# A change to a kernel

A Trainium2 kernel in raw Bass. Each change is traced through the code before it is run; then its result is given, and at the end why.

## The inputs

From the reference program:

~~~python
D_MODEL = 1024
BATCH = 1
SEQ = 256
DEPTH = 2
DEC_BATCH = 8
DEC_SEQ = 8
PAST_LEN = 2048
PAGE_SIZE = 128
A_HEADS = 4
A_DK = 128
A_DV = 128
CONV_W = 4
A_CONV_DIM = A_HEADS * (2 * A_DK + A_DV)
A_GATE = A_HEADS * A_DV
B_HEADS = 4
B_DK = 128
B_DV = 128
B_QK = B_HEADS * B_DK
B_VD = B_HEADS * B_DV
ROPE_BASE = 10000.0
CHUNK = 64
C_HD = 64
C_HEADS = D_MODEL // C_HD
C_DECAY_LORA = 64
C_AAA_LORA = 64
C_GATE_LORA = 128
RWKV_GN_EPS = 64e-5
MEM_LEN = 256
X_HEADS = 4
X_HD = D_MODEL // X_HEADS
X_DIM = X_HEADS * X_HD
N_GROUPS = 4
EXP_PER_GROUP = 8
TOP_K_IN_GROUP = 2
EXP_FF = 256
N_AB = (DEPTH + 1) // 2
N_C = DEPTH // 2
AB_IN = A_CONV_DIM + 2 * A_HEADS + A_GATE + 2 * B_QK + 2 * B_VD
AB_MIX = A_HEADS * A_DV + B_HEADS * B_DV
DEEPNORM_ALPHA = (2.0 * DEPTH) ** 0.25
DEEPNORM_BETA = (8.0 * DEPTH) ** -0.25
LN_EPS = 1e-5
RMS_EPS = 1e-6
kernel_name = 'hybrid_deltanet_retention_rwkv7_hmoe_step'
F32 = jnp.float32
~~~

The reference program's inputs, by name, type and shape:

~~~text
x_prompt: float32 [1, 256, 1024]
x_sample: float32 [8, 8, 1024]
mem_prompt: float32 [1, 256, 1024]
cache_mem_k: float32 [2, 8, 256, 4, 256]
cache_mem_v: float32 [2, 8, 256, 4, 256]
state_conv_a: float32 [1, 8, 3, 1536]
state_delta: float32 [1, 8, 4, 128, 128]
state_ret: float32 [1, 8, 4, 128, 128]
state_shift_c: float32 [1, 8, 1024]
state_wkv: float32 [1, 8, 16, 64, 64]
ab_w_in: float32 [1, 1024, 4104]
ab_conv_w: float32 [1, 4, 1536]
ab_a_log: float32 [1, 4]
ab_dt_bias: float32 [1, 4]
ab_norm_w: float32 [1, 128]
ab_w_out: float32 [1, 1024, 1024]
c_mu: float32 [1, 6, 1024]
c_w_r: float32 [1, 1024, 1024]
c_w_k: float32 [1, 1024, 1024]
c_w_v: float32 [1, 1024, 1024]
c_w0: float32 [1, 1024]
c_w_w1: float32 [1, 1024, 64]
c_w_w2: float32 [1, 64, 1024]
c_a0: float32 [1, 1024]
c_w_a1: float32 [1, 1024, 64]
c_w_a2: float32 [1, 64, 1024]
c_w_g1: float32 [1, 1024, 128]
c_w_g2: float32 [1, 128, 1024]
c_k_k: float32 [1, 1024]
c_k_a: float32 [1, 1024]
c_r_k: float32 [1, 16, 64]
c_ln_w: float32 [1, 1024]
c_ln_b: float32 [1, 1024]
c_w_out: float32 [1, 1024, 1024]
x_w_q: float32 [2, 1024, 1024]
x_w_k: float32 [2, 1024, 1024]
x_w_v: float32 [2, 1024, 1024]
x_w_o: float32 [2, 1024, 1024]
moe_w_grp: float32 [2, 1024, 4]
moe_b_grp: float32 [2, 4]
moe_w_exp: float32 [2, 4, 1024, 8]
moe_b_exp: float32 [2, 4, 8]
moe_w1: float32 [2, 4, 8, 1024, 256]
moe_w3: float32 [2, 4, 8, 1024, 256]
moe_w2: float32 [2, 4, 8, 256, 1024]
ln_w: float32 [2, 3, 1024]
ln_b: float32 [2, 3, 1024]
~~~

## The kernel

This version passes the check below. Parts that the changes do not touch are left out, as marked.

~~~python
import contextlib
import numpy as np
import concourse.bass as bass
from concourse import mybir
F32 = mybir.dt.float32
I32 = mybir.dt.int32
ALU = mybir.AluOpType
ACT = mybir.ActivationFunctionType
AX = mybir.AxisListType.X
D = 1024
KT = D // 128
SEQ, SEQS, STEPS = 256, 8, 8
SAMPLE = SEQS * STEPS
TOK = SEQ + SAMPLE
# ... lines 15 to 28 left out
PAST = 2048
def constants():
# ... lines 31 to 40 left out
    for s in (1, 2, 4, 8, 16, 32):
        same = i[:, None] // (2 * s) == i[None, :] // (2 * s)
        parts[f"level{s}"] = same & (i[:, None] // s % 2 == 1) & (i[None, :] // s % 2 == 0)
        parts[f"upper{s}"] = np.tile(parts[f"level{s}"][0:64, 0:64].T, (2, 1))
# ... lines 45 to 47 left out
    parts["ident_chunk"] = np.tile(np.eye(64), (2, 1))
    parts["pair"] = i[:, None] // 64 == i[None, :] // 64
    half = 64
    inv = np.float32(10000.0) ** (-np.linspace(0.0, 1.0, half, dtype=np.float32))
    pos = np.concatenate([np.arange(256), PAST + np.arange(64) % 8, np.zeros(64)]).astype(np.float32)
# ... lines 53 to 69 left out
    at, cols = {}, 0
# ... lines 71 to 73 left out
        at[name] = (cols, a.shape[1])
# ... lines 75 to 80 left out
    def up(self, by=1):
        self.sent += by
        return self.sem, by
    def at(self, n):
        return self.sem, self.base + n
class Kernel:
    def __init__(self, nc, ins, outs, at, stack):
        self.nc, self.ins, self.outs, self.at, self.stack = nc, ins, outs, at, stack
# ... lines 89 to 95 left out
    def phase(self, *names):
        got = [self.sem(n) for n in names]
        for s in got:
            s.base = s.sent
        with self.nc.Block() as block:
            yield (block, *got)
    def sb(self, stack, name, shape, dt=F32):
        self.uid += 1
        return stack.enter_context(self.nc.sbuf_tensor(f"{name}_{self.uid}", shape, dt))
    def const(self, name, rows=128):
        a, n = self.at[name]
        return self.cst[0:rows, a:a + n]
def chain(eng, sig):
    def link(ins):
        ins.then_inc(*sig.up())
        eng.wait_ge(sig.sem, sig.sent)
# ... lines 112 to 116 left out
def weight_chunks(K):
    I = K.ins
    chunks, first = [], {}
# ... lines 120 to 143 left out
    I = K.ins
    up = [(lambda s, j=j: s.rearrange("p (k j f) -> p k j f", k=KT, j=2)[:, :, j, :],
           I[w][layer, g, e].rearrange("(k p) f -> p k f", p=128)) for j, w in enumerate(("moe_w1", "moe_w3"))]
# ... lines 147 to 154 left out
def run_ahead(K, sp, first, full, counts):
    for n, count in enumerate(counts):
        sp.wait_ge(*full.at(count))
# ... lines 158 to 162 left out
def transpose_phase(K, groups):
    nc = K.nc
    with K.phase("tr_full", "tr_act", "tr_dve") as (block, full, by_act, by_dve):
# ... lines 166 to 170 left out
        def _(pe):
            for n, (srcs, dst) in enumerate(groups):
                if n >= 4:
                    pe.wait_ge(*(by_act if n % 2 == 0 else by_dve).at((n - 4) // 2 + 1))
                for j, s in enumerate(srcs):
                    last = nc.tensor.transpose(view(n)[:, j, :], s, K.const("ident")[0:s.shape[0], 0:s.shape[0]])
                last.then_inc(*full.up())
        @block.scalar
        def _(act):
            for n in range(0, len(groups), 2):
                act.wait_ge(*full.at(n + 1))
                nc.scalar.copy(groups[n][1], view(n)).then_inc(*by_act.up())
        @block.vector
        def _(dve):
            for n in range(1, len(groups), 2):
                dve.wait_ge(*full.at(n + 1))
                nc.vector.tensor_copy(groups[n][1], view(n)).then_inc(*by_dve.up())
def token_major_phase(K, first, n_chunks, xT, tiles, dest, stores=(), stored_later=None,
# ... lines 189 to 191 left out
    with K.phase("mm_full", "mm_act", "mm_dve", "stored", "aside_step") as (
# ... lines 193 to 207 left out
            def _(pool):
                aside(pool, scaled)
# ... lines 210 to 223 left out
        def _(act):
            for n in range(0, len(units), 2):
                act.wait_ge(*full.at(n + 1))
                g, t = units[n]
                nc.scalar.copy(dest(g, t), K.ps[n % 4][0:tiles[t][1], :]).then_inc(*by_act.up())
        @block.vector
        def _(dve):
            for n in range(1, len(units), 2):
                dve.wait_ge(*full.at(n + 1))
                g, t = units[n]
                nc.vector.tensor_copy(dest(g, t), K.ps[n % 4][0:tiles[t][1], :]).then_inc(*by_dve.up())
# ... lines 235 to 238 left out
        def _(sp):
            run_ahead(K, sp, first, full, [4 * (g + 1) for g in range(n_chunks)])
# ... lines 241 to 254 left out
        def _(act):
            for f in range(0, 4 * n_chunks, 2):
                act.wait_ge(*full.at(f + 1))
                for dst, src in dest(f, K.ps[f % 4]):
                    last = nc.scalar.copy(dst, src)
                last.then_inc(*by_act.up())
        @block.vector
        def _(dve):
            for f in range(1, 4 * n_chunks, 2):
                dve.wait_ge(*full.at(f + 1))
                for dst, src in dest(f, K.ps[f % 4]):
                    last = nc.vector.tensor_copy(dst, src)
                last.then_inc(*by_dve.up())
# ... lines 268 to 274 left out
def row_broadcast(ap, rows=128):
# ... lines 276 to 280 left out
        last = nc.vector.bn_stats(stats[0:rows, h, :], K.x[0:rows, t, h * 512:(h + 1) * 512])
# ... lines 282 to 297 left out
            def _(sp):
                sp.dma_start(lnw[:, :], row_broadcast(K.ins["ln_w"][layer, which])).then_inc(*rows_in.up(16))
                sp.dma_start(lnb[:, :], row_broadcast(K.ins["ln_b"][layer, which])).then_inc(*rows_in.up(16))
                run_ahead(K, sp, first, full, [TILES, TILES])
# ... lines 302 to 315 left out
            def _(act):
                for t in range(TILES):
                    act.wait_ge(*var.at(t + 1))
                    nc.scalar.activation(mv[0:ROWS[t], t, 2:3], mv[0:ROWS[t], t, 1:2], ACT.Sqrt).then_inc(*std.up())
# ... lines 320 to 353 left out
    nc, I, O = K.nc, K.ins, K.outs
# ... lines 355 to 372 left out
        def _(dve):
            nc.vector.memset(raw[:, :, 0:3], 0.0)
        @block.tensor
        def _(pe):
            pe.wait_ge(*loaded.at(48))
            for t in range(TILES):
                for k in range(KT):
                    last = nc.tensor.matmul(K.ps[4][0:ROWS[t], 8 * t:8 * t + 8], K.xT[:, k, cols_of(t)],
                                            wab[:, k, :], start=(k == 0), stop=(k == KT - 1))
            last.then_inc(*full.up())
# ... lines 383 to 419 left out
        def _(pe):
            for f, (srcs, dst) in enumerate(groups):
                last = nc.tensor.transpose(K.ps[f % 4][:, f // 4 * 24:f // 4 * 24 + 24], srcs[0],
                                           K.const("ident")[0:24, 0:24])
            last.then_inc(*full.up())
        @block.vector
        def _(dve):
            dve.wait_ge(*full.at(1))
            for f, (srcs, dst) in enumerate(groups):
                src = K.ps[f % 4][:, f // 4 * 24:f // 4 * 24 + 24].rearrange("p (a b j) -> p a b j", a=1, b=SEQS)
                nc.vector.tensor_copy(dst, src)
# ... lines 431 to 458 left out
            def _(pool):
                nc.gpsimd.tensor_copy(last3[:, :, 0:3], raw[:, :, SEQ:SEQ + 3])
                nc.gpsimd.tensor_copy(last3[:, :, 3:27].rearrange("p f (b j) -> p f b j", b=SEQS),
                                      samples[:, :, :, STEPS:STEPS + 3])
            @block.scalar
            def _(act):
                for f in range(12):
                    act.wait_ge(*conv.at(f + 1))
                    nc.scalar.activation(place(f), place(f), ACT.Silu)
# ... lines 468 to 476 left out
            def _(sp):
                sp.dma_start(O[4][0, 0], tail[0:3, :]).then_inc(*stored.up(16))
                sp.dma_start(O[9][0].rearrange("b j n -> (b j) n"), tail[3:27, :]).then_inc(*stored.up(16))
                sp.wait_ge(*stored.at(32))
            @block.gpsimd
            def _(pool):
                for n, (i, h) in enumerate(heads):
                    if n >= 2:
                        pool.wait_ge(*summed.at(n - 1))
                    nc.gpsimd.tensor_tensor(sq[:, n % 2, :], kq[:, i, h, :], kq[:, i, h, :], ALU.mult
                                            ).then_inc(*sqd.up())
            @block.tensor
            def _(pe):
                for n in range(8):
                    pe.wait_ge(*sqd.at(n + 1))
                    if n >= 2:
                        pe.wait_ge(*rooted.at(n - 1))
                    nc.tensor.matmul(K.ps[n % 2][:, 0:TOK], K.const("ones"), sq[:, n % 2, :], start=True, stop=True
                                     ).then_inc(*summed.up())
# ... lines 496 to 517 left out
def ab_rotary(K, st, qk, kq):
    nc = K.nc
    with contextlib.ExitStack() as tmp:
        t1 = K.sb(tmp, "t1", [128, 8, 64])
        t2 = K.sb(tmp, "t2", [128, 8, 64])
# ... lines 523 to 544 left out
def invert_phase(K, low, T, R, work, units, levels):
    nc = K.nc
    c, y = work
    with K.phase("inv_cut", "inv_y", "inv_yc", "inv_d", "inv_t", "inv_r") as (block, cut, ys, yc, ds, ts, rs):
        steps = [(s, n) for s in levels for n in range(len(units)) if s in units[n][2]]
        prior = {}
# ... lines 551 to 553 left out
        def _(pool):
            for m, (s, n) in enumerate(steps):
                i, rows, _ = units[n]
                if m >= 2:
                    pool.wait_ge(*ys.at(m - 1))
                mask = K.const(f"level{s}")[0:rows, 0:rows].unsqueeze(1).broadcast_to([rows, 4, rows])
                nc.gpsimd.tensor_tensor(c[0:rows, m % 2, :, 0:rows], low[0:rows, i, :, 0:rows], mask, ALU.mult
                                        ).then_inc(*cut.up())
        @block.tensor
        def _(pe):
            for m, (s, n) in enumerate(steps):
                i, rows, _ = units[n]
                b = m % 2
                pe.wait_ge(*cut.at(m + 1))
                if prior[m] >= 0:
                    pe.wait_ge(*ts.at(prior[m] + 1))
                    pe.wait_ge(*rs.at(prior[m] + 1))
                if m >= 2:
                    pe.wait_ge(*yc.at(m - 1))
# ... lines 573 to 575 left out
                last.then_inc(*ys.up())
                pe.wait_ge(*yc.at(m + 1))
                if m >= 2:
                    pe.wait_ge(*ts.at(m - 1))
                    pe.wait_ge(*rs.at(m - 1))
# ... lines 581 to 586 left out
                last.then_inc(*ds.up())
        @block.scalar
        def _(act):
            for m, (s, n) in enumerate(steps):
                i, rows, _ = units[n]
                act.wait_ge(*ys.at(m + 1))
                if m >= 2:
                    act.wait_ge(*ds.at(m - 1))
                nc.scalar.copy(y[0:rows, m % 2, :, 0:rows],
                               K.ps[m % 2][0:rows, 0:4 * rows].rearrange("p (h n) -> p h n", h=4)).then_inc(*yc.up())
        @block.vector
        def _(dve):
            for m, (s, n) in enumerate(steps):
                i, rows, _ = units[n]
                dve.wait_ge(*ds.at(m + 1))
# ... lines 602 to 605 left out
def first_level(K, low, T, R, units):
    nc = K.nc
    with K.phase("vector_step") as (block, step):
        @block.vector
        def _(dve):
            link = chain(dve, step)
            for i, rows, _ in units:
                d = T[0:rows, i, :, 0:rows]
                mask = K.const("level1")[0:rows, 0:rows].unsqueeze(1).broadcast_to([rows, 4, rows])
# ... lines 615 to 620 left out
def ab_scan(K, st, kq, v, kd, ab, o):
    nc, I, O = K.nc, K.ins, K.outs
    qkd = K.sb(st, "qkd", [128, TILES, 8, 128])
    R = K.sb(st, "R", [128, TILES, 4, 128])
# ... lines 625 to 630 left out
    with contextlib.ExitStack() as tmp:
# ... lines 632 to 639 left out
        T = K.sb(tmp, "T", [128, TILES, 4, 128])
# ... lines 641 to 645 left out
            def _(sp):
                sp.dma_start(arow[:, 0:4], row_broadcast(I["ab_a_log"][0])).then_inc(*loaded.up(16))
                sp.dma_start(arow[:, 4:8], row_broadcast(I["ab_dt_bias"][0])).then_inc(*loaded.up(16))
# ... lines 649 to 790 left out
    nc, I, O = K.nc, K.ins, K.outs
    with contextlib.ExitStack() as tmp:
        S = K.sb(tmp, "S", [128, 8, 128])
# ... lines 794 to 797 left out
def ab_chunk(K, n, kq, v, kd, qkd, R, egc, nbeg, total, o, S, vn, r_):
    nc, I, O = K.nc, K.ins, K.outs
    sample = n == 4
    t, off = (2, 0) if sample else (n // 2, 64 * (n % 2))
    sl = slice(off, off + 64)
    c = slice(AT[t] + off, AT[t] + off + 64)
    with contextlib.ExitStack() as tmp:
        if sample:
            ab_sample_states(K, tmp, kq)
        with K.phase("ks_full", "r_done", "vn_full", "vn_done", "o_full", "o_scaled", "o_done", "su_full",
# ... lines 808 to 810 left out
            def _(pe):
# ... lines 812 to 839 left out
                last.then_inc(*of.up())
# ... lines 841 to 847 left out
            def _(act):
                act.wait_ge(*vf.at(1))
                nc.scalar.copy(vn[sl, :, :], K.ps[3][sl, :].rearrange("p (h n) -> p h n", h=4)).then_inc(*vd.up())
# ... lines 851 to 856 left out
            def _(dve):
# ... lines 858 to 874 left out
                dve.wait_ge(*of.at(1))
# ... lines 876 to 886 left out
                def _(sp):
                    sp.wait_ge(*sd.at(1))
                    for q, i in ((0, 5), (1, 6)):
                        sp.dma_start(O[i][0, 0].rearrange("h k v -> k h v"), S[:, 4 * q:4 * q + 4, :]
                                     ).then_inc(*out.up(16))
                    sp.wait_ge(*out.at(32))
        if sample:
            ab_sample_update(K, tmp, kd, v, vn, total)
def ab_sample_states(K, tmp, kq):
    nc, I = K.nc, K.ins
    K.byst = K.sb(tmp, "byst", [128, 8, 2, SAMPLE])
    K.state = K.sb(tmp, "state", [128, 2, SEQS, 128])
    with K.phase("st_in0", "st_in1", "st_full", "st_done") as (block, in0, in1, full, done):
        ins = (in0, in1)
        @block.sync
        def _(sp):
            for h in range(8):
                if h >= 2:
                    sp.wait_ge(*full.at(h - 1))
                src = I["state_delta" if h < 4 else "state_ret"][0, :, h % 4].rearrange("b k v -> k b v")
                sp.dma_start(K.state[:, h % 2, :, :], src).then_inc(*ins[h % 2].up(16))
        @block.tensor
        def _(pe):
            for h in range(8):
# ... lines 911 to 913 left out
                bank = K.ps[h % 2][:, 0:2 * SAMPLE].rearrange("p (i c) -> p i c", i=2)
# ... lines 915 to 920 left out
        def _(act):
            for h in range(8):
                act.wait_ge(*full.at(h + 1))
                nc.scalar.copy(K.byst[:, h, :, :], K.ps[h % 2][:, 0:2 * SAMPLE].rearrange("p (i c) -> p i c", i=2)
                               ).then_inc(*done.up())
def ab_sample_update(K, tmp, kd, v, vn, total):
    nc, I, O = K.nc, K.ins, K.outs
# ... lines 928 to 979 left out
    nc, I = K.nc, K.ins
# ... lines 981 to 988 left out
            def _(sp):
                for t in range(TILES):
                    sp.dma_start(gate[0:ROWS[t], t, :], K.scratch["gate"][cols_of(t), :]).then_inc(*loaded.up(16))
                sp.dma_start(nw[:, :], row_broadcast(I["ab_norm_w"][0])).then_inc(*loaded.up(16))
# ... lines 993 to 1036 left out
    K.caches_in = [[K.sem(f"{n}_in{i}") for i in range(CACHES)] for n in ("keys", "values")]
# ... lines 1038 to 1056 left out
    nc, I, O = K.nc, K.ins, K.outs
# ... lines 1058 to 1062 left out
            def _(act):
                act.dma_start(mem[:, :, :], I["mem_prompt"][0].rearrange("(t p) n -> p t n", p=128)
                              ).then_inc(*loaded.up(16))
                act.wait_ge(*loaded.at(16))
# ... lines 1067 to 1084 left out
def attend_prompt(K, layer, qT, kT, v, oT, caches, stored):
    nc = K.nc
    with contextlib.ExitStack() as tmp:
# ... lines 1088 to 1093 left out
            def _(sp):
                for b in range(CACHES):
                    for which in range(2):
                        load_cache(K, sp, layer, b, which, caches, K.caches_in[which])
            @block.gpsimd
            def _(pool):
                nc.gpsimd.memset(qT[:, :, TOK:WIDE], 0.0)
# ... lines 1101 to 1121 left out
            def _(act):
                for n in range(8):
                    act.wait_ge(*maxed.at(n + 1))
                    nc.scalar.activation(p[:, n, :], K.ps[n][:, 0:MEM], ACT.Exp,
                                         scale=XSCALE, bias=col[:, 1, n:n + 1], accum_out=col[:, 2, n:n + 1]
                                         ).then_inc(*exped.up())
        transpose_phase(K, [([p[:, 4 * q + j, m * 128:(m + 1) * 128] for j in range(4)],
                             pT[:, m, 4 * q:4 * q + 4, :]) for m in range(2) for q in range(2)])
        with K.phase("mm_full", "mm_act") as (block, full, by_act):
            @block.sync
            def _(sp):
                sp.wait_ge(*stored.at(32))
# ... lines 1134 to 1144 left out
            def _(act):
                for f in range(KT):
                    act.wait_ge(*full.at(f + 1))
                    nc.scalar.copy(oT[:, f, 0:SEQ], K.ps[f % 4][:, 0:SEQ]).then_inc(*by_act.up())
def attend_samples(K, layer, qT, oT, caches):
    nc = K.nc
    kc, vc = caches
    with contextlib.ExitStack() as tmp:
# ... lines 1153 to 1158 left out
        with K.phase("kt_full", "kt_act", "kt_dve", "sc_full", "max_done", "exp_done", "p_done", "pt_full",
# ... lines 1160 to 1165 left out
            def _(sp):
                for b in range(CACHES, SEQS + 2):
# ... lines 1168 to 1170 left out
                    if b - 2 >= CACHES:
                        sp.wait_ge(*of.at(b - 2 - CACHES + 1))
                        load_cache(K, sp, layer, b - 2, 1, caches, vin)
            @block.tensor
            def _(pe):
# ... lines 1176 to 1205 left out
                def outputs(b):
# ... lines 1207 to 1216 left out
                    last.then_inc(*of.up())
# ... lines 1218 to 1239 left out
            def _(act):
# ... lines 1241 to 1247 left out
                def copy_outputs(b):
                    act.wait_ge(*of.at(b + 1))
                    if b >= 2:
                        act.wait_ge(*otf.at(b - 1))
                    nc.scalar.copy(o[:, b % 2, :], K.ps[6][:, 0:256]).then_inc(*oa.up())
                copy_keys(0)
                for b in range(SEQS):
# ... lines 1255 to 1264 left out
                    if b >= 2:
                        act.wait_ge(*of.at(b - 1))
# ... lines 1267 to 1302 left out
def moe(K, layer):
    with contextlib.ExitStack() as st:
        R = {"slot": K.sb(st, "slot", [128, TILES, 2]), "rows": K.sb(st, "rows", [128, 4, TOK]),
# ... lines 1306 to 1313 left out
def route(K, tmp, layer, R):
    nc, I = K.nc, K.ins
    T = TILES
# ... lines 1317 to 1331 left out
    with K.phase("loaded", "ab_full", "r_exp", "vector_step", "r_sub", "r_sel", "r_pos", "r_cols", "r_rows", "r_copied",
# ... lines 1333 to 1354 left out
        def _(pe):
# ... lines 1356 to 1369 left out
            last.then_inc(*pos.up())
# ... lines 1371 to 1377 left out
        def _(act):
            act.wait_ge(*sub.at(1))
            nc.scalar.activation(a[:, :, :], a[:, :, :], ACT.Exp)
            nc.scalar.activation(m[:, 5, :], m[:, 4, :], ACT.Exp).then_inc(*exped.up())
        @block.vector
        def _(dve):
            link = chain(dve, step)
            tt = nc.vector.tensor_tensor
            def wide(col, n):
# ... lines 1387 to 1410 left out
            tt(m[:, 4, :], m[:, 3, :], m[:, 2, :], ALU.subtract).then_inc(*sub.up())
# ... lines 1412 to 1415 left out
            tt(sel[2][:, :, :], sel[0][:, :, :], sel[1][:, :, :], ALU.add).then_inc(*seld.up())
# ... lines 1417 to 1426 left out
            dve.wait_ge(*pos.at(1))
# ... lines 1428 to 1452 left out
    I = K.ins
    E = Experts()
    E.R = R
# ... lines 1456 to 1462 left out
    E.up = [K.ring[:, E.slot[2 * j], :].rearrange("p (k i f) -> p k i f", k=KT, i=2) for j in range(2)]
# ... lines 1464 to 1498 left out
        def _(pe):
            over = pe.value_load(R["over"][0:1, 0:1], min_val=0, max_val=1)
            with pe.If(over < 1):
                few_tensor(K, E, pe)
            with pe.Else():
                all_tensor(K, E, pe)
        @block.scalar
        def _(act):
            over = act.value_load(R["over"][0:1, 0:1], min_val=0, max_val=1)
            with act.If(over < 1):
                few_scalar(K, E, act)
            with act.Else():
                all_scalar(K, E, act)
        @block.vector
        def _(dve):
            over = dve.value_load(R["over"][0:1, 0:1], min_val=0, max_val=1)
            with dve.If(over < 1):
                few_vector(K, E, dve)
            with dve.Else():
                all_vector(K, E, dve)
# ... lines 1519 to 1603 left out
def few_scalar(K, E, act):
# ... lines 1605 to 1612 left out
    def turned(p):
        act.wait_ge(sig["e_turned"], p + 1)
        nc.scalar.copy(E.hT[:, :, :], K.ps[5][:, 0:FF].rearrange("p (f s) -> p f s", f=2)).then_inc(sig["e_ht"], 1)
    def rows(p):
        act.wait_ge(E.down_read.sem, p * 2 + (E.down_read.base + 2))
        nc.scalar.copy(E.y[:, 0:512], K.ps[6][:, :]).then_inc(sig["e_y_act"], 1)
# ... lines 1619 to 1635 left out
def few_vector(K, E, dve):
    nc, sig, R = K.nc, E.sig, E.R
# ... lines 1638 to 1657 left out
    def product(p):
        dve.wait_ge(sig["e_silu"], p + 1)
        v.tensor_tensor(E.h[:, :], E.hs[:, :], K.ps[5][:, FF:2 * FF], ALU.mult).then_inc(sig["e_hidden"], 1)
    def spread(p, wait):
        for i in range(2):
            last = v.scalar_tensor_tensor(E.spread[:, 1 + i, :], R["rows"][:, i, :], E.index[:, 0:1],
                                          R["rows"][:, 2 + i, :], ALU.is_equal, ALU.mult)
# ... lines 1665 to 1692 left out
def all_tensor(K, E, pe):
    nc, sig = K.nc, E.sig
    zero = E.zero
    pe.sem_inc(sig["a_y_full"], 1)
    pe.wait_ge(sig["a_zeroed"], 1)
    for t in range(TILES):
        for half in range(2):
            nc.tensor.matmul(total_bank(K, t, half), zero[:, 0:ROWS[t]], zero[:, :], start=True, stop=False,
                             skip_group_check=True)
    with pe.Fori(0, PAIRS) as it:
        for j in range(2):
# ... lines 1704 to 1712 left out
            pe.sem_inc(E.up_read.sem, 1)
# ... lines 1714 to 1723 left out
            pe.sem_inc(E.down_read.sem, 1)
    for t in range(TILES):
        for half in range(2):
# ... lines 1727 to 1738 left out
def all_vector(K, E, dve):
    nc, sig = K.nc, E.sig
    nc.vector.memset(E.zero[:, :], 0.0).then_inc(sig["a_zeroed"], 1)
    dve.sem_inc(sig["a_h_read"], 1)
    dve.sem_inc(sig["a_hidden"], 1)
# ... lines 1744 to 1754 left out
def moe_norm(K, st, layer):
    nc, I = K.nc, K.ins
    with contextlib.ExitStack() as tmp:
        lnw, lnb = K.sb(tmp, "lnw", [128, D]), K.sb(tmp, "lnb", [128, D])
        stats, mv = K.sb(tmp, "stats", [128, 2, 6]), K.sb(tmp, "mv", [128, TILES, 4])
        late = K.sb(tmp, "late", [SAMPLE, 512])
        with K.phase("loaded", "ln_var", "ln_std", "vector_step", "late_copied") as (
                block, rows_in, var, std, step, copied):
            @block.sync
            def _(sp):
                sp.dma_start(lnw[:, :], row_broadcast(I["ln_w"][layer, 2])).then_inc(*rows_in.up(16))
                sp.dma_start(lnb[:, :], row_broadcast(I["ln_b"][layer, 2])).then_inc(*rows_in.up(16))
            @block.scalar
            def _(act):
                nc.scalar.copy(late[:, :], total_bank(K, 2, 1)).then_inc(*copied.up())
                for t in range(TILES):
                    act.wait_ge(*var.at(t + 1))
                    nc.scalar.activation(mv[0:ROWS[t], t, 2:3], mv[0:ROWS[t], t, 1:2], ACT.Sqrt).then_inc(*std.up())
            @block.vector
            def _(dve):
                link = chain(dve, step)
# ... lines 1776 to 1781 left out
                        last = nc.vector.scalar_tensor_tensor(xs, xs, ALPHA, src, ALU.mult, ALU.add)
                    link(last)
                    if t == 0:
                        dve.wait_ge(*rows_in.at(32))
                    norm_tile(K, dve, link, std, var, t, ROWS[t], stats, mv, lnw, lnb)
C_HEADS = 16
def rwkv_mixer(K):
    nc, I, O = K.nc, K.ins, K.outs
    rwkv_project(K)
    with contextlib.ExitStack() as st:
# ... lines 1792 to 1802 stand in the diff
    tiles = [(AT[t], ROWS[t]) for t in range(TILES)]
    with contextlib.ExitStack() as st:
        shift = K.sb(st, "shift", [SEQS, D])
        cols = K.sb(st, "cols", [48, 128])
        shT = K.sb(st, "shT", [128, KT, SEQS])
        mu = K.sb(st, "mu", [128, 6, KT])
        xx = K.sb(st, "xx", [128, KT, TOK])
        mixes = K.sb(st, "mix", [128, 2, KT, TOK])
        outs = K.sb(st, "out", [128, 2, TILES, D])
        hT = K.sb(st, "hT", [128, TOK])
        l1 = {"w": K.sb(st, "w1", [128, KT, 64]), "a": K.sb(st, "a1", [128, KT, 64]),
              "g": K.sb(st, "g1", [128, KT, 128])}
        l2 = {"w": K.sb(st, "w2", [64, D]), "a": K.sb(st, "a2", [64, D]), "g": K.sb(st, "g2", [128, D])}
        row = {"w": K.sb(st, "w0", [128, D]), "a": K.sb(st, "a0", [128, D])}
        with K.phase("loaded", "stored") as (block, loaded, shifted):
# ... lines 1818 to 1832 left out
        transpose_phase(K, [([shift[:, (4 * q + j) * 128:(4 * q + j + 1) * 128] for j in range(4)],
                             shT[:, 4 * q:4 * q + 4, :]) for q in range(2)]
                        + [([cols[:, :]], mu[:, :, :].rearrange("p i k -> p (i k)").unsqueeze(1))])
        with K.phase("z_done") as (block, done):
            @block.vector
            def _(dve):
# ... lines 1839 to 1842 left out
                ds = xx[:, :, SEQ:TOK].rearrange("p k (b s) -> p k b s", b=SEQS)
                for k in range(KT):
                    nc.vector.tensor_tensor(ds[:, k, :, 1:8], xs[:, k, :, 0:7], xs[:, k, :, 1:8], ALU.subtract)
                nc.vector.tensor_tensor(ds[:, :, :, 0], shT[:, :, :], xs[:, :, :, 0], ALU.subtract)
# ... lines 1847 to 1873 left out
            def _(dve):
                mixture(0)
# ... lines 1876 to 1882 left out
def rwkv_low_rank(K, index, n, inner, mix, out, hT, l1, l2, row, stores, stored, aside, before):
    nc = K.nc
    m = 128 if n == "g" else 64
    with K.phase("l1_full", "l1_done", "l2_full", "l2_done", "l2_step", "aside_step") as (
            block, f1, d1, f2, d2, step, scaled):
        if aside:
            @block.gpsimd
            def _(pool):
                aside(pool, scaled)
# ... lines 1892 to 1904 left out
        def _(act):
            act.wait_ge(*f1.at(1))
            nc.scalar.activation(hT[0:m, :], K.ps[0][0:m, 0:TOK], inner).then_inc(*d1.up())
            for t in range(TILES):
                r = ROWS[t]
                if n == "g":
                    act.wait_ge(*f2.at(t + 1))
                    for g in range(2):
                        last = nc.scalar.copy(out[0:r, t, g * 512:(g + 1) * 512], K.ps[1 + 2 * t + g][0:r, :])
                    last.then_inc(*d2.up())
                else:
                    act.wait_ge(*step.at(t + 1))
                    nc.scalar.activation(out[0:r, t, :], out[0:r, t, :], ACT.Sigmoid).then_inc(*d2.up())
        if n != "g":
            @block.vector
            def _(dve):
                for t in range(TILES):
                    r = ROWS[t]
                    dve.wait_ge(*f2.at(t + 1))
                    for g in range(2):
                        c = slice(g * 512, (g + 1) * 512)
                        last = nc.vector.tensor_tensor(out[0:r, t, c], K.ps[1 + 2 * t + g][0:r, :],
                                                       row[n][0:r, c], ALU.add)
                    last.then_inc(*step.up())
        @block.sync
        def _(sp):
            sp.wait_ge(*d2.at(TILES))
            for dst, src in stores:
                sp.dma_start(dst, src).then_inc(*stored.up(16))
# ... lines 1934 to 1940 stand in the diff
    names = ["r", "k", "v", "w", "a"]
    d = {n: K.sb(st, "in_" + n, [128, D]) for n in names}
    bonus = K.sb(st, "bonus", [128, C_HEADS])
    ec = K.sb(st, "ec", [128, KT, 8])
    y = d["w"]
    with contextlib.ExitStack() as outer:
        ktr = K.sb(outer, "ktr", [128, KT, 2, rows])
        bkn = K.sb(outer, "bkn", [128, KT, 2, rows])
# ... lines 1949 to 1955 stand in the diff
                rwkv_chunk(K, tmp, t, chunk, d, ec, ktr, mats, H, y, byst if t == 2 else None)
            if t == 2:
                rwkv_sample_update(K, d, ec, S, mats)
    if t == 1:
        rwkv_prompt_state(K, H)
    rwkv_output(K, t, d, bonus, y, yT)
def rwkv_factors(K, tmp, t, d, bonus, ec, ktr, bkn):
    nc, I = K.nc, K.ins
    rows, kind = ROWS[t], tile_kind(t)
    r = slice(0, rows)
    kt = K.sb(tmp, "kt", [128, D])
    t1 = K.sb(tmp, "t1", [128, D])
# ... lines 1968 to 1974 stand in the diff
        @block.sync
        def _(sp):
            for n in d:
                sp.dma_start(d[n][r, :], K.scratch[n][cols_of(t), :]).then_inc(*loaded.up(16))
            for n, src in (("k_k", I["c_k_k"][0]), ("k_a", I["c_k_a"][0]),
                           ("r_k", I["c_r_k"][0].rearrange("h n -> (h n)"))):
                sp.dma_start(vec[n][:, :], row_broadcast(src)).then_inc(*loaded.up(16))
        @block.tensor
        def _(pe):
            pe.wait_ge(*lw.at(1))
# ... lines 1985 to 1992 left out
        def _(act):
# ... lines 1994 to 1998 left out
            for g in range(2):
                c = slice(g * 512, (g + 1) * 512)
                nc.scalar.activation(y_neg[r, c], K.ps[g][r, :], ACT.Exp, scale=-1.0)
                last = nc.scalar.activation(y_pos[r, c], K.ps[g][r, :], ACT.Exp)
# ... lines 2003 to 2006 left out
        def _(dve):
# ... lines 2008 to 2011 left out
            link(nc.vector.tensor_tensor(kt[r, :], d["k"][r, :], vec["k_k"][r, :], ALU.mult))
            link(nc.vector.tensor_tensor(t1[r, :], kt[r, :], kt[r, :], ALU.mult))
            nc.vector.tensor_reduce(ss[r, 0, :], h3(t1), AX, ALU.add).then_inc(*rooted.up())
            nc.vector.scalar_tensor_tensor(t2[r, :], d["a"][r, :], -1.0, vec["k_a"][r, :], ALU.add, ALU.mult)
            dve.wait_ge(*by_act.at(1))
            link(nc.vector.reciprocal(ss[r, 2, :], ss[r, 1, :]))
            link(nc.vector.scalar_tensor_tensor(d["k"][r, :], t2[r, :], 1.0, d["k"][r, :], ALU.add, ALU.mult))
            link(nc.vector.tensor_tensor(h3(kt), h3(kt), ss[r, 2, :].unsqueeze(2).broadcast_to([rows, C_HEADS, 64]),
                                         ALU.mult))
            link(nc.vector.tensor_tensor(t1[r, :], d["r"][r, :], d["k"][r, :], ALU.mult))
            link(nc.vector.tensor_tensor(t1[r, :], t1[r, :], vec["r_k"][r, :], ALU.mult))
# ... lines 2023 to 2025 left out
            for g in range(2):
                c = slice(g * 512, (g + 1) * 512)
                last = nc.vector.scalar_tensor_tensor(d["w"][r, c], d["w"][r, c], -1.0, K.ps[g][r, :],
                                                      ALU.mult, ALU.add)
            last.then_inc(*kkd.up())
            nc.vector.tensor_tensor(d["a"][r, :], d["a"][r, :], y_neg[r, :], ALU.mult)
            nc.vector.tensor_tensor(d["k"][r, :], d["k"][r, :], y_neg[r, :], ALU.mult)
            nc.vector.tensor_tensor(d["r"][r, :], d["r"][r, :], y_pos[r, :], ALU.mult)
            dve.wait_ge(*by_act.at(4))
            nc.vector.tensor_tensor(kt[r, :], kt[r, :], d["w"][r, :], ALU.mult)
    groups = []
    for q in range(2):
        for src, dst, i in ((kt, ktr, 0), (d["r"], ktr, 1), (d["a"], bkn, 0), (d["k"], bkn, 1)):
# ... lines 2039 to 2045 stand in the diff
    chunks = [slice(64 * c, 64 * c + 64) for c in range(rows // 64)]
    mats = {n: K.sb(tmp, "m_" + n, [128, 2, 8, 64]) for n in ("n", "rb", "rk", "R")}
    with contextlib.ExitStack() as t2:
# ... lines 2049 to 2055 stand in the diff
            def _(pe):
                for half in range(2):
                    for h in range(8):
                        f = 4 * half + h // 2
                        k = slice(64 * (h % 2), 64 * (h % 2) + 64)
                        c = slice(h // 2 * 128, h // 2 * 128 + 128)
                        for sl in chunks:
                            for i in range(2):
                                last = nc.tensor.matmul(K.ps[4 * half + 2 * (h % 2) + i][sl, c], bkn[k, f, i, sl],
                                                        ktr[k, f, :, sl], start=True, stop=True)
                    last.then_inc(*full.up())
            @block.vector
            def _(dve):
                for half in range(2):
                    dve.wait_ge(*full.at(half + 1))
                    for i, j, dst, mask in ((0, 0, up, "above"), (0, 1, mats["rb"], "upto"),
                                            (1, 0, mats["n"], "above"), (1, 1, mats["rk"], "upto")):
                        m = K.const(f"{mask}_chunk_{kind}")[r, :].unsqueeze(1).broadcast_to([rows, 4, 64])
                        for e in range(2):
                            src = K.ps[4 * half + 2 * e + i][r, :].rearrange("p (h j n) -> p h j n", h=4, j=2)
                            if dst is up:
                                nc.vector.scalar_tensor_tensor(dst[r, half, e::2, :], src[:, :, j, :], -1.0, m,
# ... lines 2078 to 2139 stand in the diff
            for m, (s, half) in enumerate(steps):
                if m < len(steps) - 2:
                    dve.wait_ge(*ds.at(2 + 2 * m + 2))
                    nc.vector.tensor_tensor(T[r, half], T[r, half], bank(4 + half), ALU.subtract).then_inc(*ts.up())
# ... lines 2144 to 2149 stand in the diff
    sl = slice(64 * chunk, 64 * chunk + 64)
    with contextlib.ExitStack() as t2:
        u = K.sb(t2, "u", [128, D])
        s = K.s_all if t == 2 else K.sb(t2, "s", [128, D])
        change = K.sb(t2, "change", [128, KT, 128])
        with K.phase("u_full", "u_act", "u_dve", "s_full", "s_act", "s_dve", "y_full", "h_full", "vector_step") as (
                block, uf, ua, ud, sf, sa, sd, yf, hf, step):
            def from_state(bank, half, p, i):
                f = 4 * half + p
                out = bank[sl, p * 128:(p + 1) * 128]
# ... lines 2160 to 2162 left out
                elif not first:
                    nc.tensor.matmul(out, ktr[:, f, i, sl], H[:, f, :], start=True, stop=False,
                                     skip_group_check=True)
            def columns(half, h):
                return slice(512 * half + 64 * h, 512 * half + 64 * h + 64)
            @block.tensor
            def _(pe):
                for half in range(2):
                    bank = K.ps[4 * half]
                    for p in range(4):
                        from_state(bank, half, p, 0)
                        for h in (2 * p, 2 * p + 1):
                            last = nc.tensor.matmul(bank[sl, h * 64:h * 64 + 64], mats["n"][sl, half, h, :],
                                                    d["v"][sl, columns(half, h)], start=first, stop=True,
                                                    skip_group_check=True)
                    last.then_inc(*uf.up())
                for half in range(2):
                    pe.wait_ge(*(ud if half else ua).at(1))
                    for h in range(8):
                        last = nc.tensor.matmul(K.ps[4 * half + 1][sl, h * 64:h * 64 + 64],
                                                mats["R"][sl, half, h, :], u[sl, columns(half, h)],
                                                start=True, stop=True)
                    last.then_inc(*sf.up())
                for half in range(2):
                    pe.wait_ge(*(sd if half else sa).at(1))
                    if t < 2:
                        for p in range(4):
                            c = slice(512 * half + p * 128, 512 * half + p * 128 + 128)
                            out = K.ps[4 * half + 3][:, p * 128:(p + 1) * 128]
                            nc.tensor.matmul(out, d["a"][sl, c], s[sl, c], start=True, stop=False)
                            last = nc.tensor.matmul(out, d["k"][sl, c], d["v"][sl, c], start=False, stop=True)
                        last.then_inc(*hf.up())
                    bank = K.ps[4 * half + 2]
                    for p in range(4):
                        from_state(bank, half, p, 1)
                        for h in (2 * p, 2 * p + 1):
                            out, c = bank[sl, h * 64:h * 64 + 64], columns(half, h)
                            nc.tensor.matmul(out, mats["rb"][sl, half, h, :], s[sl, c], start=first, stop=False,
# ... lines 2201 to 2205 left out
            def _(act):
                act.wait_ge(*uf.at(1))
                nc.scalar.copy(u[sl, 0:512], K.ps[0][sl, :]).then_inc(*ua.up())
                act.wait_ge(*sf.at(1))
                nc.scalar.copy(s[sl, 0:512], K.ps[1][sl, :]).then_inc(*sa.up())
# ... lines 2211 to 2214 left out
            def _(dve):
                link = chain(dve, step)
                dve.wait_ge(*uf.at(2))
                nc.vector.tensor_copy(u[sl, 512:D], K.ps[4][sl, :]).then_inc(*ud.up())
                dve.wait_ge(*sf.at(2))
                nc.vector.tensor_copy(s[sl, 512:D], K.ps[5][sl, :]).then_inc(*sd.up())
# ... lines 2221 to 2239 left out
    K.s_all = K.sb(outer, "s_all", [128, D])
    S = K.sb(outer, "S", [128, SEQS, KT, 128])
# ... lines 2242 to 2247 left out
            def _(sp):
                for b in range(SEQS):
                    if b >= 2:
                        sp.wait_ge(*arrived[b % 2].at(32 * (b // 2)))
                    load_states(K, sp, S[:, b, :, :], b, arrived[b % 2])
            @block.gpsimd
            def _(pool):
                nc.gpsimd.memset(S[0:64, :, :, 64:128], 0.0).then_inc(*zlow.up())
# ... lines 2256 to 2308 left out
def rwkv_sample_update(K, d, ec, S, mats):
    nc, I, O = K.nc, K.ins, K.outs
    cut = [[mats[n][:, :, :, :].rearrange("p a h n -> p (a h n)") for n in pair] for pair in (("n", "rb"), ("rk", "R"))]
    with K.phase("cut_done", "ch_full", "ch_done", "stored", "vector_step") as (block, cd, chf, chd, stored, step):
        @block.sync
        def _(sp):
            for b in range(SEQS):
                sp.wait_ge(*chd.at(b + 1))
                for e in range(2):
                    dst = O[13][0, b].rearrange("(f e) v k -> e v f k", e=2)[e]
                    sp.dma_start(dst, S[64 * e:64 * e + 64, b, :, 64 * e:64 * e + 64]).then_inc(*stored.up(16))
            sp.wait_ge(*stored.at(32 * SEQS))
# ... lines 2321 to 2365 left out
        S = K.sb(tmp, "S", [128, KT, 128])
# ... lines 2367 to 2369 left out
            def _(sp):
                for e in range(2):
                    dst = O[8][0, 0].rearrange("(f e) v k -> e v f k", e=2)[e]
                    sp.dma_start(dst, S[64 * e:64 * e + 64, :, 64 * e:64 * e + 64]).then_inc(*out.up(16))
                sp.wait_ge(*out.at(32))
def rwkv_output(K, t, d, bonus, y, yT):
    nc, I = K.nc, K.ins
    rows = ROWS[t]
# ... lines 2378 to 2385 left out
            def _(sp):
                sp.dma_start(g[r, :], K.scratch["g"][cols_of(t), :]).then_inc(*loaded.up(16))
                sp.dma_start(w[:, :], row_broadcast(I["c_ln_w"][0])).then_inc(*loaded.up(16))
                sp.dma_start(b[:, :], row_broadcast(I["c_ln_b"][0])).then_inc(*loaded.up(16))
            @block.scalar
            def _(act):
                act.wait_ge(*var.at(1))
                nc.scalar.activation(s[r, 1, :], s[r, 1, :], ACT.Sqrt, scale=1.0 / 64, bias=K.epsg[r, 0:1]
                                     ).then_inc(*std.up())
# ... lines 2395 to 2421 left out
def inference_step(nc, ins, outs, at, probe=None):
    stack = contextlib.ExitStack()
    with stack:
        K = Kernel(nc, ins, outs, at, stack)
        K.scratch = {n: nc.dram_tensor("scratch_" + n, (TOK, D), F32, kind="Internal").ap()
                     for n in ("gate", "r", "k", "v", "w", "a", "g")}
        K.scratch["gates"] = nc.dram_tensor("scratch_gates", (EXPERTS, TOK), F32, kind="Internal").ap()
        K.scratch["cols"] = nc.dram_tensor("scratch_cols", (4, TOK), F32, kind="Internal").ap()
        K.cst = K.sb(stack, "cst", [128, ins["constants"].shape[1]])
        K.x = K.sb(stack, "x", [128, TILES, D])
        K.xT = K.sb(stack, "xT", [128, KT, TOK])
        K.ring = K.sb(stack, "ring", [128, RING, SLOT])
        K.eps6, K.eps5, K.epsg = (K.sb(stack, "eps", [128, 1]) for _ in range(3))
        K.ps = [stack.enter_context(nc.psum_tensor(f"bank{b}", [128, 512], F32)) for b in range(8)]
        K.arrived = [stack.enter_context(nc.semaphore(f"weights_arrived{b}")) for b in range(RING)]
        K.chunks, K.first = weight_chunks(K)
        total = [0] * RING
        K.arrival = []
# ... lines 2440 to 2454 left out
            def _(dve):
                nc.vector.memset(K.eps6[:, :], 1e-6)
                nc.vector.memset(K.eps5[:, :], LN_EPS)
                nc.vector.memset(K.epsg[:, :], GN_EPS)
# ... lines 2459 to 2477 left out
        def _(sp):
            for t in range(2):
                sp.dma_start(K.outs[0][0, t * 128:(t + 1) * 128, :], K.x[:, t, :]).then_inc(*out.up(16))
            sp.dma_start(K.outs[1].rearrange("b s d -> (b s) d"), K.x[0:SAMPLE, 2, :]).then_inc(*out.up(16))
            sp.wait_ge(*out.at(48))
# ... lines 2483 to 2486 left out
    table, at = constants()
# ... lines 2488 to 2494 left out
~~~

## The check

Each version is built for the chip and then run in the instruction-level simulator with its race detector on. The run must end, and the outputs must be finite and agree with the reference within bounds. A version can fail by a data race, a semaphore race, a deadlock, NaN or inf, wrong values, a read of memory that it has not written, or a refusal by the build. The simulator fills memory that was never written with NaN and refuses most reads of bytes that still belong to an earlier tile. The race detector takes semaphore waits and drains, with what follows from them, as order. Queue order serves between TensorE's matmuls and transposes, except in the row-tile case below; on another engine it does not order a compute instruction's write after an earlier compute instruction's read, whatever the distance. It also counts as data races, when nothing orders them, two engines on one PSUM bank and 32-partition quadrant, reads included; two matmuls from different row tiles of one tiling mode into one bank and quadrant; and two Pool instructions in which different Q7 cores both read or both write the same 16 partitions, the cores being counted from each operand's start partition. A wait on an engine's compute instruction covers its earlier compute instructions. Most reads of SBUF or PSUM bytes last written under another tensor's name are refused, padding included.

## Change 1, to the kernel above

~~~diff
--- before.py
+++ after.py
@@ -1792,11 +1792,19 @@
         yT = K.sb(st, "yT", [128, KT, TOK])
         prompt = contextlib.ExitStack()
         H = K.sb(prompt, "H", [128, KT, 128])
+        wide = {n: K.sb(prompt, "wide_" + n, [128, 2, 8, 128]) for n in ("cut", "y", "R")}
+        with K.phase() as (block,):
+            for engine, names in ((block.gpsimd, ("cut",)), (block.vector, ("y", "R"))):
+                @engine
+                def _(eng):
+                    for n in names:
+                        eng.memset(wide[n][0:64, :, :, 64:128], 0.0)
+                        eng.memset(wide[n][64:128, :, :, 0:64], 0.0)
         for t in range(TILES):
             if t == 2:
                 prompt.close()
             with contextlib.ExitStack() as tt:
-                rwkv_tile(K, tt, t, H, yT)
+                rwkv_tile(K, tt, t, H, yT, wide if t < 2 else None)
         add_and_norm_phase(K, K.first["c_out"], yT, 1, 0)
 def rwkv_project(K):
     nc, I, O = K.nc, K.ins, K.outs
@@ -1934,7 +1942,7 @@
             before(sp, index)
             if n == "g":
                 before(sp, index + 1)
-def rwkv_tile(K, st, t, H, yT):
+def rwkv_tile(K, st, t, H, yT, wide):
     nc, I, O = K.nc, K.ins, K.outs
     rows, kind = ROWS[t], tile_kind(t)
     r = slice(0, rows)
@@ -1949,7 +1957,7 @@
         with contextlib.ExitStack() as tmp:
             rwkv_factors(K, tmp, t, d, bonus, ec, ktr, bkn)
         with contextlib.ExitStack() as tmp:
-            mats = rwkv_matrices(K, tmp, t, ktr, bkn)
+            mats = rwkv_matrices(K, tmp, t, ktr, bkn, wide)
             if t == 2:
                 byst, S = rwkv_sample_states(K, tmp, ktr)
             for chunk in range(2 if t < 2 else 1):
@@ -1968,7 +1976,7 @@
     t2 = K.sb(tmp, "t2", [128, D])
     vec = {n: K.sb(tmp, "vec_" + n, [128, D]) for n in ("k_k", "k_a", "r_k")}
     ss = K.sb(tmp, "ss", [128, 3, C_HEADS])
-    y_neg, y_pos = K.sb(tmp, "neg", [128, D]), K.sb(tmp, "pos", [128, D])
+    y_neg, y_pos = vec["k_k"], K.sb(tmp, "pos", [128, D])
     h3 = lambda a: a[r, :].rearrange("p (h n) -> p h n", h=C_HEADS)
     with K.phase("loaded", "f_lw", "sum_full", "f_kk", "scalar_step", "vector_step", "f_root") as (
             block, loaded, lw, summed, kkd, by_act, by_dve, rooted):
@@ -2039,7 +2047,7 @@
             groups.append(([src[r, (4 * q + j) * 128:(4 * q + j + 1) * 128] for j in range(4)],
                            dst[:, 4 * q:4 * q + 4, i, :]))
     transpose_phase(K, groups)
-def rwkv_matrices(K, tmp, t, ktr, bkn):
+def rwkv_matrices(K, tmp, t, ktr, bkn, wide):
     nc = K.nc
     rows, kind = ROWS[t], tile_kind(t)
     r = slice(0, rows)
@@ -2049,7 +2057,7 @@
         up = K.sb(t2, "up", [128, 2, 8, 64])
         T = K.sb(t2, "T", [128, 2, 8, 64])
         R = mats["R"]
-        cut = K.sb(t2, "cut", [128, 2, 8, 64])
+        cut = None if wide else K.sb(t2, "cut", [128, 2, 8, 64])
         y = K.sb(t2, "y", [128, 2, 8, 64])
         with K.phase("int_full") as (block, full):
             @block.tensor
@@ -2078,62 +2086,83 @@
                                                                ALU.mult, ALU.mult)
                             else:
                                 nc.vector.tensor_tensor(dst[r, half, e::2, :], src[:, :, j, :], m, ALU.mult)
-        rwkv_invert(K, t, chunks, up, T, R, cut, y)
+        rwkv_invert(K, t, wide, up, T, R, cut, y)
     return mats
-def rwkv_invert(K, t, chunks, up, T, R, cut, y):
+def rwkv_invert(K, t, wide, up, T, R, cut, y):
     nc = K.nc
     rows = ROWS[t]
     r = slice(0, rows)
     levels = [2, 4, 8, 16, 32] if t < 2 else [2, 4]
     steps = [(s, half) for s in levels for half in range(2)]
     bank = lambda b: K.ps[b][r, :].rearrange("p (h n) -> p h n", h=8)
-    with K.phase("inv_cut", "inv_y", "inv_yc", "inv_d", "inv_t", "inv_r", "vector_step") as (
-            block, cutd, ys, yc, ds, ts, rs, step):
-        def product(b, lhsT, rhs, half):
+    blocks = [(slice(0, 64), slice(0, 64)), (slice(64, 128), slice(64, 128))]
+    narrow = {"cut": cut, "y": y, "R": R}
+    def stationary(name, half, h):
+        return wide[name][:, half, h, :] if wide else narrow[name][r, half, h, :]
+    with K.phase("inv_cut", "inv_y", "inv_yc", "inv_d", "inv_t", "inv_r", "inv_rw", "vector_step") as (
+            block, cutd, ys, yc, ds, ts, rs, rw, step):
+        def product(b, name, rhs, half):
             for h in range(8):
-                for sl in chunks:
-                    last = nc.tensor.matmul(K.ps[b][sl, 64 * h:64 * h + 64], lhsT(half, h, sl), rhs(half, h, sl),
-                                            start=True, stop=True)
+                last = nc.tensor.matmul(K.ps[b][r, 64 * h:64 * h + 64], stationary(name, half, h), rhs(h),
+                                        start=True, stop=True)
             return last
-        of = lambda m: lambda half, h, sl: m[sl, half, h, :]
         @block.gpsimd
         def _(pool):
             for m, (s, half) in enumerate(steps):
                 if m >= 2:
                     pool.wait_ge(*ys.at(m - 1))
-                mask = K.const(f"upper{s}")[r, :].unsqueeze(1).broadcast_to([rows, 8, 64])
-                nc.gpsimd.tensor_tensor(cut[r, half], up[r, half], mask, ALU.mult).then_inc(*cutd.up())
+                if wide:
+                    for p, c in blocks:
+                        mask = K.const(f"upper{s}")[p, :].unsqueeze(1).broadcast_to([64, 8, 64])
+                        last = nc.gpsimd.tensor_tensor(wide["cut"][p, half, :, c], up[p, half], mask, ALU.mult)
+                    last.then_inc(*cutd.up())
+                else:
+                    mask = K.const(f"upper{s}")[r, :].unsqueeze(1).broadcast_to([rows, 8, 64])
+                    nc.gpsimd.tensor_tensor(cut[r, half], up[r, half], mask, ALU.mult).then_inc(*cutd.up())
         @block.tensor
         def _(pe):
             for half in range(2):
-                pe.wait_ge(*rs.at(half + 1))
-                product(4 + half, of(R), lambda half, h, sl: K.const("ident_chunk")[sl, :], half).then_inc(*ds.up())
+                pe.wait_ge(*rw.at(half + 1))
+                product(4 + half, "R", lambda h: K.const("ident_chunk")[r, :], half).then_inc(*ds.up())
             for level in range(len(levels)):
                 for half in range(2):
                     m = 2 * level + half
                     pe.wait_ge(*cutd.at(m + 1))
                     pe.wait_ge(*ts.at(m + 1))
-                    product(half, of(cut), of(T), half).then_inc(*ys.up())
+                    product(half, "cut", lambda h: T[r, half, h, :], half).then_inc(*ys.up())
                 for half in range(2):
                     m = 2 * level + half
                     pe.wait_ge(*yc.at(m + 1))
                     pe.wait_ge(*rs.at(m + 1))
-                    product(2 + half, of(y), of(R), half).then_inc(*ds.up())
+                    product(2 + half, "y", lambda h: R[r, half, h, :], half).then_inc(*ds.up())
                     if level < len(levels) - 1:
-                        product(4 + half, of(R), of(y), half).then_inc(*ds.up())
+                        pe.wait_ge(*rw.at(m + 1))
+                        product(4 + half, "R", lambda h: y[r, half, h, :], half).then_inc(*ds.up())
         @block.scalar
         def _(act):
             for m, (s, half) in enumerate(steps):
                 act.wait_ge(*ys.at(m + 1))
+                if wide:
+                    for p, c in blocks:
+                        nc.scalar.copy(wide["y"][p, half, :, c], bank(half)[p])
                 nc.scalar.copy(y[r, half], bank(half)).then_inc(*yc.up())
         @block.vector
         def _(dve):
             link = chain(dve, step)
+            def widen(half, count):
+                dve.wait_ge(*rs.at(count))
+                if wide:
+                    for p, c in blocks:
+                        last = nc.vector.tensor_copy(wide["R"][p, half, :, c], R[p, half])
+                    last.then_inc(*rw.up())
+                else:
+                    dve.sem_inc(*rw.up())
             ident = K.const("ident_chunk")[r, :].unsqueeze(1).broadcast_to([rows, 8, 64])
             mask = K.const("upper1")[r, :].unsqueeze(1).broadcast_to([rows, 8, 64])
             for half in range(2):
                 link(nc.vector.tensor_tensor(R[r, half], up[r, half], mask, ALU.mult))
                 nc.vector.tensor_tensor(R[r, half], ident, R[r, half], ALU.subtract).then_inc(*rs.up())
+                widen(half, half + 1)
             for half in range(2):
                 dve.wait_ge(*ds.at(half + 1))
                 nc.vector.tensor_copy(T[r, half], bank(4 + half)).then_inc(*ts.up())
@@ -2144,6 +2173,8 @@
                 else:
                     dve.wait_ge(*ds.at(2 + 2 * (len(steps) - 2) + m - len(steps) + 3))
                 nc.vector.tensor_tensor(R[r, half], R[r, half], bank(2 + half), ALU.subtract).then_inc(*rs.up())
+                if m < len(steps) - 2:
+                    widen(half, m + 3)
 def rwkv_chunk(K, tmp, t, chunk, d, ec, ktr, mats, H, y, byst):
     nc = K.nc
     first = t == 0 and chunk == 0
~~~

### Trace

1. Hunks in order.
- `rwkv_mixer`: three SBUF tiles `wide` ("cut", "y", "R"), [128,2,8,128] fp32; a phase in which Pool and DVE zero the off-diagonal blocks; `wide` goes to tiles 0 and 1.
- `rwkv_tile`: takes `wide` and passes it on.
- `rwkv_factors`: `y_neg` becomes `vec["k_k"]`; tile "neg" goes.
- `rwkv_matrices`: no `cut` tile when `wide` is set; `chunks` is no longer passed on.
- `rwkv_invert`: one matmul per head over rows `r`; new semaphore `rw`; Pool, ScalarE and DVE write the diagonal blocks of `wide`; PE waits on `rw`; banks 0 to 5.
- Last hunk: `widen(half, m + 3)` after each update of `R`.

2. Space. Each `wide` tile is 2·8·128·4 = 8192 bytes per partition, 24576 in all. Dropping "neg" returns 4096 in the factor scope, and dropping `cut` 4096 in the matrix scope. Net growth is 20480 bytes for t < 2. For t = 2, `prompt.close()` frees `wide`. `RING`, `SLOT` and the constant width are left out, so the total cannot be formed.

3. Zeroing phase. The `@engine` decorator runs inside its own loop trip, so `names` is the right tuple. Pool issues `memset(wide["cut"][0:64, :, :, 64:128])`, then `memset(wide["cut"][64:128, :, :, 0:64])`. Counted from each start partition, both use cores 0 to 3, on partitions 0-63 and 64-127. No 16 partitions are written by both. DVE zeroes "y" and "R" in disjoint bytes. The first reads come several phases later. The diagonal blocks get their first writes in `rwkv_invert`.

4. Is the alias `y_neg = vec["k_k"]` a write before the last read? DVE reads it in `link(tensor_tensor(kt, d["k"], vec["k_k"]))`, then raises `rooted` two instructions later. ScalarE writes `y_neg` from `K.ps[g]`. `rooted` is raised by DVE for the root of `ss`, and DVE then waits `by_act.at(1)`, so ScalarE's first count follows that root. The ScalarE lines 1994 to 1998 that hold the wait on `rooted` are left out. If the wait stands there, before the Exp loop, it covers the earlier read. The printed lines show no fault here. The name is the same tensor, so the later reads of `y_neg` are legal.

5. Arithmetic. `wide[name][:, half, h, :]` is 128×128 and block-diagonal: block (0:64, 0:64) and block (64:128, 64:128). `lhsT.T @ rhs` with `rhs` of [128, 64] gives rows 0-63 from chunk 0 and rows 64-127 from chunk 1, as the two chunk matmuls did. The zeros meet finite `rhs` values. Output is 64 columns per head, 512 per bank. Each matmul has `start=True, stop=True` on its own columns, so nothing accumulates.

6. Pool writes of `wide["cut"]`. Per step there are two instructions, on partitions 0-63 and 64-127, with input, mask and output all starting at the same partition. Step m+1 repeats the same ranges with the same core mapping, on the other half. All earlier Pool work here ran in another phase. The write at m = 2 follows PE's read at m = 0 through `pool.wait_ge(*ys.at(m - 1))`, that is `ys` ≥ 1. `cutd` rides on the second instruction and covers the first. For tile 1 the phase boundary separates its writes from tile 0's reads.

7. Counts of `rw`, t < 2: 10 steps. The first two `widen` calls give `rw` = 1, 2. Step m < 8 gives `rw` = m + 3, up to 10. `rs` follows the same numbering: 1, 2, then m + 3. `widen` waits `rs.at(count)` with exactly the count just raised, so the copy out of `R` follows the subtract. PE waits `rw.at(m + 1)` for m ≤ 7: m = 0 needs 1, m = 2 needs 3 (step 0's copy, same half), m = 7 needs 8 (step 5). All are reached, since step m−2 depends only on PE work issued earlier. No cycle forms.

8. Is `wide["R"]` overwritten while PE reads it? `ds` is 2 after the first products; step m < 8 raises it to 2m+3 (bank 2+half) and 2m+4 (bank 4+half). DVE waits `ds.at(2 + 2 * m + 2)` before its updates, so the `widen` of step m follows PE's read of `wide["R"]` in step m. At m = 0 that is `ds` ≥ 4. The subtract into `R` at step m follows the `widen` read of step m−2, because PE waited `rw.at(m + 1)` before raising `ds` to 2m+4. For m = 8 and 9, PE does not wait on `rw` again: the last waits are `rw.at(7)` and `rw.at(8)`.

9. Follow that gap. Step 6 ends with `widen(0, 9)`, which reads `R[p, 0]` and raises `rw` to 9. Step 7 ends with `widen(1, 10)`, which reads `R[p, 1]` and raises `rw` to 10. The guard `if level < len(levels) - 1` skips `pe.wait_ge(*rw.at(m + 1))` at level 4, so nobody waits for 9 or 10. Step 8 writes `R[r, 0]` after `ds.at(2 + 16 + 8 - 10 + 3)` = 19.
- Does anything order that write after the read in `widen(0, 9)`? Step 7's `widen` waits `rs.at(10)`, raised by step 7's subtract, which comes after step 6's copies in the DVE stream. A wait on an engine's compute instruction covers its earlier compute instructions, so step 8 is ordered.
- Step 9 writes `R[r, 1]` after `ds.at(20)`. The read is `widen(1, 10)`, issued after the subtract that gave `rs` = 10. The count `ds` = 20 comes from `product(3, "y", R[r, 1])`, after `yc.at(10)` and `rs.at(10)`. `yc` 10 follows `ys` 10, which follows `cutd.at(10)` and `ts.at(10)`. `ts` 10 is step 7's update of `T`, issued before both the subtract and the copies. None of these waits names a DVE instruction at or after the copies of `widen(1, 10)`. Step 8's subtract raises `rs` to 11, but step 8 has no `widen`, and nothing waits on 11.
- So `tensor_tensor(R[r, 1], R[r, 1], bank(3), subtract)` overwrites `R[:, 1]` with only queue order after `tensor_copy(wide["R"][p, 1, :, c], R[p, 1])`. The check does not take DVE queue order for a write after a read. This pair is present in tile 0 on every schedule.

10. ScalarE. The copies into `wide["y"]` precede the copy that raises `yc`, so `yc.at(m + 1)` covers them. Their overwrite at step m follows PE's read at m−2 (`ds` 2m−1): `ys` m+1 comes from a later matmul in PE's queue, in the same full tile. Banks 0 and 1 are read by ScalarE alone and rewritten after `yc`.

11. Tile 2. `dve.sem_inc(*rw.up())` stands after `dve.wait_ge(*rs.at(count))`, so it signals a finished write. Steps are 4, `rw` reaches 4, PE needs at most 2. No copy reads `R`, so the gap of step 9 is absent, and this tile runs after tile 0 anyway.

12. Weighing. A refusal for space would come first, but it cannot be shown from the printed lines. The alias of step 4 rests on unprinted waits. The write to `R[r, 1]` at m = 9 after the read in `widen(1, 10)` is shown by printed lines, has no ordering wait, and is met in tile 0's inversion. The values would stay right in order, since that last copy is never used. The forecast is a data race.

Verdict before the run: it fails with a data race (chance of passing: 7 in 100).

### Result

The version failed with a data race.

~~~text
RaceCondition: Single-core race (core 0)
WRITE(m_R_162) without proper synchronization with prior op READ(m_R_162) which is DVE instruction #1072, but this WRITE is only synchronized with DVE instructions through #1071.
Prior Instruction I-6796 : DVE TensorCopy wait:S[inv_r]>=22 out=[dt.float32@wide_R_141_set+1024:[[2048, 64], [128, 8], [1, 64]]] in=[dt.float32@m_R_162_set+512:[[1024, 64], [1, 512]]] 
Current Instruction I-6801 : DVE TensorTensor wait:S[inv_d]>=32 out=[dt.float32@m_R_162_set+512:[[1024, 128], [1, 512]]] in=[dt.float32@m_R_162_set+512:[[1024, 128], [1, 512]], dt.float32@bank3_set:[[512, 128], [1, 512]]] op=AluOpType.subtract  update:S[inv_r]++1
~~~

## Trying a fix

Step 9 of the trace found it. DVE #1072 is the first copy of `widen(1, 10)`; the write to `m_R_162` is I-6801, step 9's subtract. `inv_r` 22 and `inv_d` 32 fit `rs.at(10)` and `ds.at(20)` over bases of 12. No PE product uses the last two widenings.

~~~diff
--- before.py
+++ after.py
@@ -2174,5 +2174,5 @@
                     dve.wait_ge(*ds.at(2 + 2 * (len(steps) - 2) + m - len(steps) + 3))
                 nc.vector.tensor_tensor(R[r, half], R[r, half], bank(2 + half), ALU.subtract).then_inc(*rs.up())
-                if m < len(steps) - 2:
+                if m < len(steps) - 4:
                     widen(half, m + 3)
 def rwkv_chunk(K, tmp, t, chunk, d, ec, ktr, mats, H, y, byst):
~~~

With 10 steps, `rw` now stops at 8, the highest count PE waits for; with 4 steps it stops at 2, again the highest. The unordered read is gone. Steps 8 and 9 still follow the earlier `R` updates through PE's `rs` waits and `ds`. No space is added. The main risk is a fault in the unprinted `rooted` wait for `y_neg`, or a space refusal, though the build already got through. Chance of passing: 85 in 100.

The patched version passed the check.

The run confirms that the version without `widen(0, 9)` and `widen(1, 10)` passes; the patched version was not run on a chip. The patch cures the fault by removing the read, and adds no wait. It gives up two widenings per prompt tile, each of two copies, that no matmul reads. A wait on `rw.at(count)` at the end of `widen`, in its `if wide:` branch, would by the code keep them.

## Why change 1 failed

The rule is the check's own: off TensorE, queue order does not order a compute instruction's write after an earlier compute instruction's read. Before the change, the reads of `R` that its in-place updates had to follow were PE's, and the `ds` waits covered them.

Only the checker objects. No matmul reads that copy, and tile 1's `widen(half, half + 1)` rewrites those blocks before PE reads them (from the code; chip not run).

The trace in hindsight. Step 9 decided it and holds. Step 1 is loose: `widen(half, m + 3)` does not follow each update of `R`, since `if m < len(steps) - 2` drops it at the last two, as steps 7 and 9 rightly have it. Step 2 is also loose: its net growth of 20480 bytes holds in the factor and matrix scopes alone. While `rwkv_chunk` and `rwkv_output` run for t < 2, neither "neg" nor `cut` stood there before, so the growth is the full 24576 bytes. Steps 2 and 4 rested on left-out lines. The build accepted the space. The patched version keeps `y_neg = vec["k_k"]` and the growth in `wide`, and it passed, so both doubts are closed for the simulator. Step 12 already saw that the last copy is never used, which is what the patch rests on. The trace named no second fault, and the runs showed none.

To carry over. When a change adds a read, such as a copy, of a buffer that the same engine (other than TensorE) overwrites in a loop, check for each trip which wait orders the next overwrite after that read. Check the last trips above all, where a guard such as `if level < len(levels) - 1` drops the consumer's wait, and ask there whether the read is still needed.
